# A change to a kernel

A Trainium2 kernel in raw Bass. Each change is traced through the code before it is run; then its result is given, and at the end why.

## The inputs

From the reference program:

~~~python
D_MODEL = 1024
BATCH = 1
SEQ = 256
DEPTH = 2
N_MIXERS = 4
N_PER_MIXER = tuple((DEPTH - m + N_MIXERS - 1) // N_MIXERS for m in range(N_MIXERS))
PLE_DIM = 256
ROPE_THETA = 10000.0
EPS = 1e-6
Q_BLOCK = 128
D_FF = (-((-8 * D_MODEL) // 3) + 255) // 256 * 256
GLA_HEADS = 4
GLA_DK = D_MODEL // 2
GLA_DV = D_MODEL
GLA_HK = GLA_DK // GLA_HEADS
GLA_HV = GLA_DV // GLA_HEADS
GLA_RANK = 16
GLA_TAU = 16.0
GLA_CHUNK = 64
GLA_IN = 2 * GLA_DK + 2 * GLA_DV + 2 * GLA_RANK
DIFF_HEAD_DIM = 64
DIFF_HEADS = D_MODEL // (2 * DIFF_HEAD_DIM)
DIFF_IN = 3 * D_MODEL
SSD_D_INNER = 2 * D_MODEL
SSD_HEAD_DIM = 64
SSD_HEADS = SSD_D_INNER // SSD_HEAD_DIM
SSD_GROUPS = 8
SSD_STATE = 128
SSD_CONV = 5
SSD_CHUNK = 128
SSD_CONV_DIM = SSD_D_INNER + 2 * SSD_GROUPS * SSD_STATE
SSD_IN = SSD_D_INNER + SSD_CONV_DIM + 2 * SSD_HEADS
DIL_PAIRS = ((128, 1), (512, 4), (2048, 16))
DIL_GROUPS = len(DIL_PAIRS)
DIL_HEADS = 16
DIL_HEAD_DIM = 64
DIL_WIDTH = DIL_HEADS * DIL_HEAD_DIM
def setup_inputs(seed=0):
    out = dict(first_inputs(seed))
    for name, value in second_inputs(seed + 1).items():
        if name != "x":
            out[name + "_2"] = value
    return out
def setup_inputs(seed=0):
    import zlib
    import numpy as np
    out = dict(_drawn_inputs(seed))
    spreads = {}
    factors = {'ple_norm': 4.369,
     'gla_b_gate_f': 8.0,
     'gla_b_gate_b': 8.0,
     'diff_lam_q1': 4.683,
     'diff_lam_k1': 6.922,
     'diff_lam_q2': 3.745,
     'diff_lam_k2': 6.36,
     'norm_g_2': 4.069,
     'q_norm_g_2': 8.0,
     'k_norm_g_2': 8.0}
    for name, (base, spread) in spreads.items():
        noise = np.random.default_rng([zlib.crc32(name.encode()), seed]).standard_normal(out[name].shape)
        drawn = base * np.exp(spread * noise) if base else spread * noise
        out[name] = jnp.asarray(drawn.astype(out[name].dtype))
    for name, factor in factors.items():
        out[name] = (out[name] * factor).astype(out[name].dtype)
    return out
~~~

## The kernel

This version passes the check below. Parts that the changes do not touch are left out, as marked.

~~~python
import math
from contextlib import ExitStack
import numpy as np
import concourse.bass as bass
from concourse import mybir
from concourse.alu_op_type import AluOpType as ALU
F32 = mybir.dt.float32
F32R = mybir.dt.float32r
U32 = mybir.dt.uint32
ACT = mybir.ActivationFunctionType
AXX = mybir.AxisListType.X
P = 128
SEQ, D = 256, 1024
TT = SEQ // P
KT = D // P
NW = 512
EPS = 1e-6
FF = (-((-8 * D) // 3) + 255) // 256 * 256
FKT = FF // P
FT = FF // 256
PLE = 256
HALF = D // 2
GLA_H, GLA_HK, GLA_HV, GLA_C, GLA_R = 4, 128, 256, 64, 16
GLA_K = GLA_H * GLA_HK
DF_H, DF_HD = 8, 64
LAMBDA_INIT = 0.8 - 0.6 * math.exp(-0.3)
MB_H, MB_HD = 16, 64
CONV_K = 3
IN, OUT = KT // 2, [KT // 4] * 4
LAYER = [IN] * FT + [FKT // 2] * 2 + [IN, 1] * 2
TILES = [1] + [IN] * 6 + [IN] * 2 + LAYER
GLA_IN, GLA_OUT, FFN_IN0 = 0, 7, 9
# ... lines 33 to 41 stand in the diff
TILES += [IN] * 8 + [IN] * 2
CV_OUT = CV_IN + 8
MB_IN = CV_OUT + 2
TILES += [IN] * 8 + OUT
MB_OUT = MB_IN + 8
END = [0]
for _n in TILES:
# ... lines 49 to 51 left out
AHEAD = 6
def plan(first, tiles, steps):
    base = END[first]
# ... lines 55 to 67 stand in the diff
    _steps.setdefault(_u, []).append(_step)
MB_PLAN = plan(MB_IN, 8, _steps)
MB_QK = (0, 1, 3, 4)
C_NORM, C_GLA, C_DF, C_QG, C_KG, C_CONV, N_COLS = 0, 64, 66, 67, 68, 69, 69 + KT * CONV_K
K_ID, K_TRI, K_MASK, K_COS, K_SIN, K_DIST, N_CONST = 0, 128, 384, 640, 768, 896, 896 + 384
R_GQ, R_GK, R_LAM, N_ROWS = 0, 128, 256, 512
T_BANKS = (4, 5, 6, 7)
class Count:
    def __init__(self, sem):
        self.sem, self.value, self.turn, self.rate = sem, {}, None, {}
    def up(self, name, by=1):
        self.value[name] = self.value.get(name, 0) + by
        return self.value[name]
    def wait(self, eng, name, value):
        if self.turn is not None:
            eng.wait_ge(self.sem(name), self.turn * self.rate[name] + value)
        elif value > 0:
            eng.wait_ge(self.sem(name), value)
    def enter(self, turn, rate):
        self.turn, self.rate, self.before = turn, rate, dict(self.value)
# ... lines 88 to 93 left out
def build(nc, stream, x, p, cols_d, rows_d, consts_d, wgate_d, out):
    ctx = ExitStack()
    with ctx:
        def sb(name, shape, dt=F32, scope=ctx):
            return scope.enter_context(nc.sbuf_tensor(name, shape, dt))
        sems = {}
        def sem(name):
            if name not in sems:
                sems[name] = ctx.enter_context(nc.semaphore(name))
            return sems[name]
        bank = [ctx.enter_context(nc.psum_tensor(f"bank{b}", [P, NW], F32)) for b in range(8)]
# ... lines 105 to 108 left out
        X = (sb("x_hi", [P, KT, SEQ], F32R), sb("x_lo", [P, KT, SEQ], F32R))
        Y = (sb("y_hi", [P, KT, SEQ], F32R), sb("y_lo", [P, KT, SEQ], F32R))
        PT = (sb("p_hi", [P, 2, SEQ], F32R), sb("p_lo", [P, 2, SEQ], F32R))
        p_tok = sb("p_tok", [P, 2, TT, PLE])
        cols = sb("cols", [P, N_COLS])
# ... lines 114 to 119 left out
        neg_half = sb("neg_half", [P, 16])
        rstd_q = sb("rstd_q", [P, TT])
        ident = consts[:, K_ID:K_ID + P]
# ... lines 123 to 127 left out
        qkT = sb("gla_qkT", [P, 2, GLA_H * SEQ], scope=s)
# ... lines 129 to 152 left out
        sig = sb("ple_gate", [P, TT, NW], scope=s)
        gated = sb("ple_gated", [P, TT, NW], scope=s)
        s.close()
# ... lines 156 to 173 stand in the diff
        cu = sb("cv_u", [P, 2, SEQ + CONV_K - 1], scope=s)
        cc = sb("cv_c", [P, 4, SEQ], scope=s)
        s.close()
        s = phase()
        mtok = sb("mb_tok", [P, 2, TT, NW], scope=s)
        msq = sb("mb_sq", [P, TT, NW], scope=s)
# ... lines 180 to 183 left out
        mss = sb("mb_ss", [P, 3, TT * 8], scope=s)
# ... lines 185 to 193 left out
        def layer(n):
            return (FFN_IN0, FFN_OUT0, PLE0) if n == 0 else (FFN_IN1, FFN_OUT1, PLE1)
        @block.sync
        def _(sp):
# ... lines 198 to 212 left out
            for half in range(2):
                sp.wait_ge(sem("h_new"), 28 + 2 * (half + 1))
                sp.dma_start(out.rearrange("(t p) d -> p t d", p=P)[:, :, half * HALF:(half + 1) * HALF],
                             h[:, :, half * HALF:(half + 1) * HALF]).then_inc(sem("out_done"), 16)
            sp.wait_ge(sem("out_done"), 32)
# ... lines 218 to 232 stand in the diff
                    .then_inc(sem("pool_step"), 1)
                c.wait(pool, "pool_step", c.up("pool_step"))
                power(ms[:, j, 0, :], ms[:, j, 1, :], rstd[:, j, :], TT, 1.0 / D).then_inc(sem("rstd"), 1)
            nc.gpsimd.memset(neg_half[:, :], -0.5).then_inc(sem("pool_step"), 1)
            c.wait(pool, "pool_step", c.up("pool_step"))
            row_norm(0)
            pool.wait_ge(sem("rstd"), 1)
            nc.gpsimd.tensor_scalar(rstd_q[:, :], rstd[:, 0, :], GLA_HK ** -0.5, None, ALU.mult)\
                .then_inc(sem("rstd_q"), 1)
            pool.wait_ge(sem("gla_sq"), TT * GLA_H)
# ... lines 243 to 255 stand in the diff
                pool.wait_ge(sem("mb_ss"), TT * (t + 1))
                power(mss[:, 0, :], mss[:, 1, :], mss[:, 2, :], TT * 8, 1.0 / MB_HD).then_inc(sem("mb_rstd"), 1)
        @block.scalar
        def _(act):
            c = Count(sem)
            pos = [0]
            A = nc.scalar.activation
            def split_to(end):
                for u in range(pos[0], min(end, UNITS)):
                    c.wait(act, f"raw{u % RAW}", 16 * (u // RAW + 1))
                    if u >= RING:
                        c.wait(act, "w_used", u - RING + 1)
                    w = 256 if u == 0 else 2 * NW
                    A(whi[:, u % RING, 0:w], raw[:, u % RAW, 0:w], ACT.Copy).then_inc(sem("w_hi"), 1)
                pos[0] = max(pos[0], min(end, UNITS))
            def lhs_hi(dst, gain, banks):
                for b in banks:
                    c.wait(act, "lhs_filled", c.up("lhs_filled"))
                    kt = 2 * (b - T_BANKS[0])
                    for k in range(2):
                        scale = 1.0 if gain is None else gain(kt + k)
                        last = A(dst[0][:, kt + k, :], bank[b][:, k * SEQ:(k + 1) * SEQ], ACT.Copy, scale=scale)
# ... lines 278 to 283 stand in the diff
                for t in range(TT):
                    c.wait(act, "stats", c.value.get("stats", 0))
                    A(junk[:, :], h[:, t, half * HALF:(half + 1) * HALF], ACT.Square,
                      accum_out=stats[:, j, half, t:t + 1]).then_inc(sem("stats"), 1)
                    c.up("stats")
            def next_lhs(j, dst, tile):
# ... lines 290 to 296 left out
            def evacuate(tile, j, dst, width, signal, func=ACT.Copy, scale=None):
                split_to(END[tile + 1] + AHEAD)
                act.wait_ge(sem("rstd"), j + 1)
                c.wait(act, "w_used", END[tile + 1])
                for t in range(TT):
                    A(dst(t), bank[2 * (tile % 2) + t][:, 0:width], func,
                      scale=(scale if scale is not None else rstd[:, j, :])[:, t:t + 1]).then_inc(sem(signal), 1)
# ... lines 304 to 339 left out
            for g in range(4):
                act.wait_ge(sem("gla_head"), 2 * (g // 2) + 2)
                for k in range(2):
                    c.wait(act, "gla_sq", c.value.get("gla_sq", 0))
                    hd = 2 * (g // 2) + k
                    A(junk[:, 0:GLA_HV], bank[2 * (g % 2) + g // 2][:, k * GLA_HV:(k + 1) * GLA_HV], ACT.Square,
                      accum_out=oss[:, 0, (g % 2) * GLA_H + hd:(g % 2) * GLA_H + hd + 1]).then_inc(sem("gla_sq"), 1)
                    c.up("gla_sq")
            lhs_hi(Y, lambda kt: cols[:, C_GLA + kt % 2:C_GLA + kt % 2 + 1], T_BANKS)
# ... lines 349 to 355 stand in the diff
                    for k in range(TT):
                        A(sg[:, (t - tin) % 2, k, :], bank[2 * (t % 2) + k][:, 0:256], ACT.Silu,
                          scale=rstd[:, j, k:k + 1]).then_inc(sem("ffn_silu"), 1)
# ... lines 359 to 383 left out
                for half in range(2):
# ... lines 385 to 392 left out
                    if half == 0:
                        split_to(END[t + 2] + 2 + AHEAD)
                        lhs_hi(Y if src is X else X, norm_gain(j + 1), (4, 5))
                        squares(j + 1, 0)
                split_to(END[tple + 4] + 1 + AHEAD)
# ... lines 398 to 458 stand in the diff
                c.wait(act, "w_used", END[t + 1])
                for k in range(TT):
                    A(cact[:, (t - CV_IN) % 2, k, 0, :], bank[2 * (t % 2) + k][:, 2 * P:3 * P], ACT.Copy,
                      scale=rstd[:, 6, k:k + 1])
                    A(cact[:, (t - CV_IN) % 2, k, 1, :], bank[2 * (t % 2) + k][:, 3 * P:4 * P], ACT.Silu,
                      scale=rstd[:, 6, k:k + 1]).then_inc(sem("cv_act"), 1)
# ... lines 465 to 483 left out
                        act.wait_ge(sem("mb_ss"), TT * m)
                    act.wait_ge(sem("mb_in"), TT * (t + 1))
                    for k in range(TT):
                        A(msq[:, k, :], mtok[:, m % 2, k, :], ACT.Square).then_inc(sem("mb_sq"), 1)
# ... lines 488 to 526 left out
        def _(dve):
# ... lines 528 to 530 left out
            def split_to(end):
                for u in range(pos[0], min(end, UNITS)):
                    c.wait(dve, "w_hi", u + 1)
                    w = 256 if u == 0 else 2 * NW
                    V.tensor_tensor(wlo[:, u % RING, 0:w], raw[:, u % RAW, 0:w],
                                    whi[:, u % RING, 0:w].bitcast(F32), ALU.subtract).then_inc(sem("w_lo"), 1)
                pos[0] = max(pos[0], min(end, UNITS))
# ... lines 538 to 544 left out
                            .then_inc(sem("lhs"), 1)
# ... lines 546 to 550 left out
                    last.then_inc(sem("lhs"), 1)
            def norm_gain(j):
                return lambda kt: cols[:, C_NORM + j * KT + kt:C_NORM + j * KT + kt + 1]
            def residual(tile, half):
                split_to(END[tile + 1] + AHEAD - 2)
                c.wait(dve, "w_used", END[tile + 1])
                for t in range(TT):
                    V.tensor_tensor(h[:, t, half * HALF:(half + 1) * HALF], h[:, t, half * HALF:(half + 1) * HALF],
                                    bank[2 * (tile % 2) + t][:, :], ALU.add).then_inc(sem("h_new"), 1)
            def mixer_out(tile, j, dst):
                residual(tile, 0)
                split_to(END[tile + 1] + 2 + AHEAD)
# ... lines 563 to 568 stand in the diff
            V.memset(zT[32:33, :], 1.0).then_inc(sem("gla_ones"), 1)
            split_to(END[2] + AHEAD)
            dve.wait_ge(sem("gla_zT_filled"), 1)
            V.tensor_copy(zT[0:32, :], bank[4][0:32, 0:SEQ]).then_inc(sem("gla_zT"), 1)
            split_to(END[3] + AHEAD)
            for g in range(4):
                dve.wait_ge(sem("gla_ln"), g + 1)
                V.scalar_tensor_tensor(la[:, g % 2, (g // 2) * GLA_K:(g // 2 + 1) * GLA_K], bank[T_BANKS[g]][:, :],
                                       0.0, gtmp[:, g, :], ALU.min, ALU.subtract).then_inc(sem("gla_la"), 1)
# ... lines 578 to 641 left out
                def product(t):
                    split_to(END[t + 1] + AHEAD)
                    for k in range(TT):
                        c.wait(dve, "ffn_silu", c.up("ffn_silu"))
                        V.scalar_tensor_tensor(mid[:, (t - tin) % 2, k, :], bank[2 * (t % 2) + k][:, 256:512],
                                               rstd[:, j, k:k + 1], sg[:, (t - tin) % 2, k, :],
                                               ALU.mult, ALU.mult).then_inc(sem("ffn_mid"), 1)
# ... lines 649 to 692 left out
                                        gated[:, k, :], ALU.add).then_inc(sem("h_new"), 1)
# ... lines 694 to 700 left out
            for w in range(2):
                for m in range(2):
# ... lines 703 to 707 left out
                    V.tensor_tensor(rot[:, w, 1, :, lo + HD2:hi], sin[:, :, HD2:DF_HD],
                                    g[:, 0:HD2].unsqueeze(1).to_broadcast([P, TT, HD2]), ALU.mult)\
                        .then_inc(sem("df_rot"), 1)
            lrow = rows[:, R_LAM:R_LAM + 4 * DF_HD].rearrange("p (a b e) -> p a b e", a=2, b=2)
            V.tensor_tensor(do[:, 0, 0:2 * DF_HD].rearrange("p (a e) -> p a e", a=2),
                            lrow[:, :, 0, :], lrow[:, :, 1, :], ALU.mult).then_inc(sem("df_lam"), 1)
            dve.wait_ge(sem("df_lam"), 1)
            V.tensor_reduce(lam[:, 0:2], do[:, 0, 0:2 * DF_HD].rearrange("p (a e) -> p a e", a=2), AXX, ALU.add)\
                .then_inc(sem("df_lam"), 1)
            def head_sums(t, sq, ss, sig_sq, sig_ss):
                dve.wait_ge(sem(sig_sq), TT * (t + 1))
                for k in range(TT):
                    V.tensor_reduce(ss[:, 0, k * 8:(k + 1) * 8], sq[:, k, :].rearrange("p (a e) -> p a e", a=8),
                                    AXX, ALU.add).then_inc(sem(sig_ss), 1)
            def head_unit(t, tok, ss, sig_rstd, signal):
                dve.wait_ge(sem(sig_rstd), t + 1)
                for k in range(TT):
# ... lines 725 to 743 stand in the diff
                                                   sn[:, m, u, :].unsqueeze(1).to_broadcast([P, 4, HD2]), ALU.mult)
                    last.then_inc(sem("df_swap"), 1)
                    dve.wait_ge(sem("df_swap"), TT * t + k + 1)
# ... lines 747 to 806 stand in the diff
                split_to(END[t + 1] + AHEAD)
                for k in range(TT):
                    c.wait(dve, "cv_act", c.up("cv_act"))
                    for m in range(2):
                        src = bank[2 * (t % 2) + k][:, (1 - m) * P:(2 - m) * P]
# ... lines 812 to 821 left out
                def step(ins):
                    ins.then_inc(sem("cv_step"), 1)
                    c.wait(dve, "cv_step", c.up("cv_step"))
# ... lines 825 to 878 left out
            def mb_y(g):
                dve.wait_ge(sem("mb_o"), 2 * (g + 1))
                dve.wait_ge(sem("mb_in"), TT * (7 + g))
                V.tensor_tensor(mz[:, :, g * NW:(g + 1) * NW], mz[:, :, g * NW:(g + 1) * NW],
                                mo[:, :, g * NW:(g + 1) * NW], ALU.mult).then_inc(sem("mb_y"), 1)
            for u, step, arg in MB_PLAN:
                split_to(u + AHEAD)
                if step == "sums":
                    head_sums(arg, msq, mss, "mb_sq", "mb_ss")
                elif step == "unit":
                    head_unit(arg, mtok, mss, "mb_rstd", "mb_unit")
                elif step == "scores":
                    mb_max(arg)
                elif step == "av" and arg % 4 == 3:
# ... lines 893 to 901 left out
        def _(pe):
# ... lines 903 to 905 left out
            def claim(b):
                if b in free:
                    c.wait(pe, *free[b])
            def product(tile, lhs, signal, kt0=0, need=None, hooks=(), width=NW, by=1, beside=None, part=None):
                pair = 2 * (tile % 2)
                hooks = dict(hooks)
                n = TILES[tile]
                for k in range(n):
                    if beside is not None:
                        beside(END[tile] + k)
                    if k in hooks:
                        hooks[k]()
                    if k == 0 and part != 1:
                        claim(pair)
                        claim(pair + 1)
                    if need is not None and need[k] is not None:
                        c.wait(pe, *need[k])
                    u = END[tile] + k
                    c.wait(pe, "w_lo", u + 1)
                    each = 2 if width == NW else KT
                    for t in range(TT):
                        for kk in range(each):
                            kt = kt0 + 2 * k + kk
# ... lines 929 to 938 left out
            def lhs_T(src, banks):
                need = []
                for b in banks:
                    claim(b)
                    for k in range(2):
                        for t in range(TT):
                            kt = 2 * (b - T_BANKS[0]) + k
# ... lines 946 to 949 left out
                    need.append(free[b])
                return need
# ... lines 952 to 962 stand in the diff
                product(tile + 1, lhs, signal, hooks=[(2, lambda: got.extend(h_T(0, version)))])
                return got
            pe.wait_ge(sem("consts_in"), 16)
            pe.wait_ge(sem("x_in"), 16)
            need = lhs_T(h, T_BANKS)
# ... lines 968 to 1137 left out
                c.up("h_new", 4)
                return half1
            half = ffn(0, X, got)
# ... lines 1141 to 1205 stand in the diff
                claim(b)
                for m in range(2):
                    for tt in range(TT):
# ... lines 1209 to 1292 left out
def _units(w, tiles):
    k = w.shape[0]
    return np.concatenate([w[:, t].reshape(k // 256, 2, P, NW).transpose(0, 2, 1, 3).reshape(k // 256, P, 2 * NW)
                           for t in tiles])
def _plain(n):
    return [slice(t, t + NW) for t in range(0, n, NW)]
def _ordered(width, *tiles):
    return [slice(t * width, (t + 1) * width) for t in tiles]
def _parts(w):
    return np.concatenate([_units(w[k:k + HALF], _plain(D)) for k in (0, HALF)])
# ... lines 1303 to 1309 left out
    up = same & (i[:, None] <= i[None, :])
    down = same & (i[:, None] >= i[None, :])
    strict = same & (i[:, None] > i[None, :])
    half = DF_HD // 2
# ... lines 1314 to 1322 left out
def kernel(**inputs):
# ... lines 1324 to 1330 left out
    def layer(n):
        gate, proj = _units(a["ple_w_gate"][n], _plain(D)), _units(a["ple_w_proj"][n], _plain(D))
        return [_units(a["ffn_w_in"][n], _grouped(2 * FF, 2, 256)), _units(a["ffn_w_out"][n], _plain(D)),
# ... lines 1334 to 1340 stand in the diff
             a["ple_norm"][1], a["norm_g_2"][0], a["norm_g_2"][1]]
    cols = np.concatenate(
        [g.reshape(-1, P).T for g in norms + [a["gla_g_out"][0], a["diff_g_sub"][0]]]
# ... lines 1344 to 1360 left out
~~~

## The check

Each version is built for the chip and then run in the instruction-level simulator with its race detector on. The run must end, and the outputs must be finite and agree with the reference within bounds. A version can fail by a data race, a semaphore race, a deadlock, NaN or inf, wrong values, a read of memory that it has not written, or a refusal by the build. The simulator fills memory that was never written with NaN and refuses most reads of bytes that still belong to an earlier tile. The race detector takes semaphore waits and drains, with what follows from them, as order. Queue order serves between TensorE's matmuls and transposes, except in the row-tile case below; on another engine it does not order a compute instruction's write after an earlier compute instruction's read, whatever the distance. It also counts as data races, when nothing orders them, two engines on one PSUM bank and 32-partition quadrant, reads included; two matmuls from different row tiles of one tiling mode into one bank and quadrant; and two Pool instructions in which different Q7 cores both read or both write the same 16 partitions, the cores being counted from each operand's start partition. A wait on an engine's compute instruction covers its earlier compute instructions. Most reads of SBUF or PSUM bytes last written under another tensor's name are refused, padding included.

## Change 1, to the kernel above

~~~diff
--- before.py
+++ after.py
@@ -33,9 +33,9 @@
 FFN_OUT0 = FFN_IN0 + FT
 PLE0 = FFN_OUT0 + 2
 DF_IN = PLE0 + 4
-TILES += [IN] * 6 + [IN] * 2 + LAYER
+TILES += [IN] * 6 + OUT + LAYER
 DF_OUT = DF_IN + 6
-FFN_IN1 = DF_OUT + 2
+FFN_IN1 = DF_OUT + 4
 FFN_OUT1 = FFN_IN1 + FT
 PLE1 = FFN_OUT1 + 2
 CV_IN = PLE1 + 4
@@ -55,13 +55,31 @@
     found = [(base + u, 1, n, step, arg) for u, row in steps.items() for n, (step, arg) in enumerate(row)]
     found += [(END[first + t + 1], 2, 0, "tile", t) for t in range(tiles)]
     return [(u, step, arg) for u, _, _, step, arg in sorted(found, key=lambda x: x[:3])]
+_steps = {1: [("second", 0)], 17: [], 18: []}
+for _n, _u in enumerate(((5, 6, 8), (8, 10, 13), (13, 15, 17), (18, 16, 18))):
+    for _step, _at in zip(("sums", "rope", "qkT"), _u):
+        _steps.setdefault(_at, []).append((_step, _n))
+_steps.setdefault(21, []).extend([("av", _h) for _h in range(4)] + [("osq", 0)])
+_steps.setdefault(25, [])
+for _h in range(DF_H):
+    _u = 14 + _h if _h < 4 else 15 + _h
+    for _step, _at in (("scores", _u), ("soft", _u + 1), ("aT", _u + 2)):
+        _steps.setdefault(_at, []).append((_step, _h))
+_steps.setdefault(22, []).append(("osums", 0))
+_steps.setdefault(23, []).append(("norm", 0))
+_steps.setdefault(24, []).append(("half", 0))
+_steps[25].extend([("av", _h) for _h in range(4, DF_H)] + [("osq", 1)])
+_steps.setdefault(26, []).append(("osums", 1))
+_steps.setdefault(27, []).append(("norm", 1))
+_steps.setdefault(28, []).append(("half", 1))
+DF_PLAN = plan(DF_IN, 6, _steps)
 _steps = {1: [("second", 0)]}
 for _h in range(MB_H):
     _u = 12 + _h if _h < 8 else 16 + _h
     _pT = _u + (3 if _h < 12 else 2)
     for _step, _at in (("scores", _u), ("exp", _u + 1), ("pT", _pT), ("av", _pT + (2 if _h < 14 else 1))):
         _steps.setdefault(_at, []).append((_step, _h))
-for _n, _u in enumerate(((4, 6, 7), (8, 10, 11), (17, 19, 20), (20, 22, 23))):
+for _n, _u in enumerate(((4, 6, 8), (8, 10, 12), (17, 19, 20), (20, 22, 23))):
     for _step, _at in zip(("sums", "unit", "qkT"), _u):
         _steps.setdefault(_at, []).append((_step, _n))
 for _u, _step in ((29, ("z", 0)), (31, ("half", 0)), (34, ("z", 1)), (35, ("half", 1))):
@@ -156,18 +174,18 @@
         s = phase()
         dtok = sb("df_tok", [P, 2, TT, NW], scope=s)
         dsq = sb("df_sq", [P, TT, NW], scope=s)
-        dm2 = sb("df_m2", [P, TT, NW], scope=s)
+        dp = sb("df_p", [P, 2, 2, TT, SEQ], scope=s)
+        daT = sb("df_aT", [P, 4, NW], scope=s)
+        dm2 = sb("df_m2", [P, NW], scope=s)
         dT = sb("df_qkT", [P, 2, DF_H, SEQ], scope=s)
         dv = sb("df_v", [P, TT, D], scope=s)
         do = sb("df_o", [P, TT, D], scope=s)
         rot = sb("df_rot", [P, 2, 2, TT, P], scope=s)
         dss = sb("df_ss", [P, 3, TT * 8], scope=s)
-        dstat = sb("df_stat", [P, 2, 16], scope=s)
+        dqr = sb("df_q_rstd", [P, 2, TT * 8], scope=s)
+        dstat = sb("df_stat", [P, DF_H, 16], scope=s)
         lam = sb("df_lam", [P, 8], scope=s)
         s.close()
-        dp = dtok[:, :, :, :].rearrange("p a t n -> p (a t n)").rearrange("p (b c q k) -> p b c q k", b=2, c=2, q=TT)
-        da = dsq[:, :, :].rearrange("p b (q k) -> p b q k", q=TT)
-        daT = dm2
         s = phase()
         cact = sb("cv_act", [P, 2, TT, 2, P], scope=s)
         cprod = sb("cv_prod", [P, 2, TT, 2, P], scope=s)
@@ -218,15 +236,12 @@
         @block.gpsimd
         def _(pool):
             c = Count(sem)
-            def power(src, mean, dst, n, scale, gain=None):
-                nc.gpsimd.tensor_scalar(mean, src, scale, EPS, ALU.mult, ALU.add).then_inc(sem("pool_step"), 1)
+            def step(ins):
+                ins.then_inc(sem("pool_step"), 1)
                 c.wait(pool, "pool_step", c.up("pool_step"))
-                last = nc.gpsimd.tensor_tensor(dst, mean, neg_half[:, 0:n], ALU.pow)
-                if gain is not None:
-                    last.then_inc(sem("pool_step"), 1)
-                    c.wait(pool, "pool_step", c.up("pool_step"))
-                    last = nc.gpsimd.tensor_scalar(dst, dst, gain, None, ALU.mult)
-                return last
+            def power(src, mean, dst, n, scale, eps=EPS):
+                step(nc.gpsimd.tensor_scalar(mean, src, scale, eps, ALU.mult, ALU.add))
+                return nc.gpsimd.tensor_tensor(dst, mean, neg_half[:, 0:n], ALU.pow)
             def row_norm(j):
                 pool.wait_ge(sem("stats"), 4 * (j + 1))
                 nc.gpsimd.tensor_tensor(ms[:, j, 0, :], stats[:, j, 0, :], stats[:, j, 1, :], ALU.add)\
@@ -243,13 +258,23 @@
             power(oss[:, 0, :], oss[:, 1, :], oss[:, 2, :], TT * GLA_H, 1.0 / GLA_HV).then_inc(sem("gla_rstd"), 1)
             for j in (1, 2, 3):
                 row_norm(j)
-            for t in range(4):
-                pool.wait_ge(sem("df_ss"), TT * (t + 1))
-                power(dss[:, 0, :], dss[:, 1, :], dss[:, 2, :], TT * 8, 1.0 / DF_HD).then_inc(sem("df_rstd"), 1)
+            for m in range(4):
+                pool.wait_ge(sem("df_ss"), TT * (m + 1))
+                dst, by = (dqr[:, m // 3, :], DF_HD ** 0.5) if m in (0, 3) else (dss[:, 2, :], 1.0)
+                power(dss[:, 0, :], dss[:, 1, :], dst, TT * 8, by * by / DF_HD, by * by * EPS)\
+                    .then_inc(sem("df_rstd"), 1)
             for g in range(2):
+                r0 = dstat[:, 4 * g:4 * g + 4, 12:14].rearrange("p a q -> p q a")
+                view = [dss[:, n, 0:8].rearrange("p (q a) -> p q a", q=TT) for n in range(3)]
+                pool.wait_ge(sem("df_recip"), 2 * 4 * (g + 1))
+                if g:
+                    pool.wait_ge(sem("df_y"), 1)
+                step(nc.gpsimd.tensor_tensor(view[1], r0, r0, ALU.mult))
                 pool.wait_ge(sem("df_oss"), TT * (g + 1))
-                power(dss[:, 0, 0:8], dss[:, 1, 0:8], dss[:, 2, 0:8], 8, 1.0 / (2 * DF_HD), 1.0 - LAMBDA_INIT)\
-                    .then_inc(sem("df_orstd"), 1)
+                step(nc.gpsimd.tensor_tensor(view[0], view[0], view[1], ALU.mult))
+                by = 1.0 / (1.0 - LAMBDA_INIT)
+                step(power(dss[:, 0, 0:8], dss[:, 1, 0:8], dss[:, 2, 0:8], 8, by * by / (2 * DF_HD), by * by * EPS))
+                nc.gpsimd.tensor_tensor(view[2], view[2], r0, ALU.mult).then_inc(sem("df_orstd"), 1)
             for j in (4, 5, 6, 7):
                 row_norm(j)
             for t in range(4):
@@ -278,6 +303,13 @@
                     last.then_inc(sem("lhs_hi"), 1)
             def norm_gain(j):
                 return lambda kt: cols[:, C_NORM + j * KT + kt:C_NORM + j * KT + kt + 1]
+            def mixer_lhs(j, dst, out):
+                split_to(END[out + 4] - 1 + AHEAD + 1)
+                lhs_hi(dst, norm_gain(j), (4, 5))
+                squares(j, 0)
+                split_to(END[out + 4] + 1 + AHEAD)
+                lhs_hi(dst, norm_gain(j), (6, 7))
+                squares(j, 1)
             def squares(j, half):
                 if j:
                     act.wait_ge(sem("h_new"), 4 * (j - 1) + 2 * (half + 1))
@@ -349,7 +381,10 @@
             def ffn(n, src):
                 tin, tout, tple = layer(n)
                 j = 3 * n + 1
-                next_lhs(j, src, tin - 2)
+                if n == 0:
+                    next_lhs(j, src, tin - 2)
+                else:
+                    mixer_lhs(j, src, tin - 4)
                 def tile(t):
                     split_to(END[t + 1] + AHEAD)
                     c.wait(act, "w_used", END[t + 1])
@@ -398,61 +433,68 @@
                 lhs_hi(Y if src is X else X, norm_gain(j + 1), (6, 7))
                 squares(j + 1, 1)
             ffn(0, X)
-            for t in range(6):
-                dst = (lambda k, t=t: dtok[:, t % 2, k, :]) if t < 4 else \
-                    (lambda k, t=t: dv[:, k, (t - 4) * NW:(t - 3) * NW])
-                split_to(END[DF_IN + t] + 1 + AHEAD)
-                if 2 <= t < 4:
+            def df_tile(t):
+                if t >= 4:
+                    evacuate(DF_IN + t, 3, lambda k: dv[:, k, (t - 4) * NW:(t - 3) * NW], NW, "df_in")
+                    return
+                if t >= 2:
                     act.wait_ge(sem("df_T_filled"), 2 * (t - 1))
-                if t >= 2:
-                    for b in range(2):
-                        g = 2 * (t - 2) + b
-                        act.wait_ge(sem("df_T_filled"), g + 1)
-                        hd = 4 * ((t - 2) % 2) + 2 * b
-                        A(dT[:, (t - 2) // 2, hd:hd + 2, :],
-                          bank[T_BANKS[g % 4]][:, :].rearrange("p (a s) -> p a s", a=2), ACT.Copy)\
-                            .then_inc(sem("df_T"), 1)
-                evacuate(DF_IN + t, 3, dst, NW, "df_in")
-                if t < 4:
-                    if t:
-                        act.wait_ge(sem("df_ss"), TT * t)
-                    act.wait_ge(sem("df_in"), TT * (t + 1))
-                    for k in range(TT):
-                        A(dsq[:, k, :], dtok[:, t % 2, k, :], ACT.Square).then_inc(sem("df_sq"), 1)
+                evacuate(DF_IN + t, 3, lambda k: dtok[:, t % 2, k, :], NW, "df_in")
+                if t:
+                    act.wait_ge(sem("df_ss"), TT * t)
+                act.wait_ge(sem("df_in"), TT * (t + 1))
+                for k in range(TT):
+                    A(dsq[:, k, :], dtok[:, t % 2, k, :], ACT.Square).then_inc(sem("df_sq"), 1)
+            def df_qkT(t):
+                for b in range(2):
+                    act.wait_ge(sem("df_T_filled"), 2 * t + b + 1)
+                    hd = 4 * (t // 2) + 2 * b
+                    A(dT[:, (0, 1, 1, 0)[t], hd:hd + 2, :], bank[6 + b][:, :].rearrange("p (a s) -> p a s", a=2),
+                      ACT.Copy).then_inc(sem("df_T"), 1)
             def df_exp(hd):
-                act.wait_ge(sem("df_max"), 3 * (hd + 1))
                 if hd >= 2:
-                    act.wait_ge(sem("df_a"), 2 * (hd - 1))
+                    act.wait_ge(sem("df_aT_filled"), hd - 1)
                 for m in range(2):
+                    act.wait_ge(sem("df_max"), 4 * hd + 2 * (m + 1))
                     for q in range(TT):
-                        A(dp[:, hd % 2, m, q, :], bank[T_BANKS[2 * (hd % 2) + m]][:, q * SEQ:(q + 1) * SEQ], ACT.Exp,
-                          scale=DF_HD ** -0.5, bias=dstat[:, hd % 2, 4 + 2 * m + q:5 + 2 * m + q],
-                          accum_out=dstat[:, hd % 2, 8 + 2 * m + q:9 + 2 * m + q]).then_inc(sem("df_exp"), 1)
+                        col = q * 8 + 2 * (hd % 4) + m
+                        A(dp[:, hd % 2, m, q, :], bank[4 + m][:, q * SEQ:(q + 1) * SEQ], ACT.Exp,
+                          scale=dqr[:, hd // 4, col:col + 1], bias=dstat[:, hd, 4 + 2 * m + q:5 + 2 * m + q],
+                          accum_out=dstat[:, hd, 8 + 2 * m + q:9 + 2 * m + q]).then_inc(sem("df_exp"), 1)
             def df_copy(hd):
                 act.wait_ge(sem("df_aT_filled"), hd + 1)
-                if hd >= 2:
-                    act.wait_ge(sem("df_av"), hd - 1)
-                A(daT[:, hd % 2, :], bank[hd % 2][:, :], ACT.Copy).then_inc(sem("df_aT"), 1)
-            act.wait_ge(sem("df_lam"), 2)
-            A(lam[:, 2:4], lam[:, 0:2], ACT.Exp).then_inc(sem("df_lamexp"), 1)
-            df_exp(0)
-            for hd in range(DF_H):
-                if hd + 1 < DF_H:
-                    df_exp(hd + 1)
-                df_copy(hd)
-                if hd % 4 == 3:
-                    act.wait_ge(sem("df_av"), hd + 1)
-                    g = hd // 4
-                    for q in range(TT):
-                        A(do[:, q, g * NW:(g + 1) * NW], bank[2 + q][:, :], ACT.Copy).then_inc(sem("df_o"), 1)
-            for g in range(2):
-                act.wait_ge(sem("df_a"), 2 * DF_H)
-                act.wait_ge(sem("df_o"), TT * (g + 1))
+                if hd >= 4:
+                    act.wait_ge(sem("df_av"), hd - 3)
+                A(daT[:, hd % 4, :], bank[6][:, :], ACT.Copy).then_inc(sem("df_aT"), 1)
+            def df_out(hd):
+                act.wait_ge(sem("df_av"), hd + 1)
+                A(do[:, :, (hd - 1) * P:(hd + 1) * P], bank[7 - hd // 2 % 2][:, :].rearrange("p (q n) -> p q n", q=TT),
+                  ACT.Copy).then_inc(sem("df_o"), 1)
+            def df_osq(g):
+                act.wait_ge(sem("df_ss"), TT * 4)
+                act.wait_ge(sem("df_o"), 2 * (g + 1))
                 if g:
                     act.wait_ge(sem("df_oss"), TT * g)
                 for q in range(TT):
                     A(dsq[:, q, :], do[:, q, g * NW:(g + 1) * NW], ACT.Square).then_inc(sem("df_osq"), 1)
-            lhs_hi(X, lambda kt: cols[:, C_DF:C_DF + 1], T_BANKS)
+            act.wait_ge(sem("df_lam"), 2)
+            A(lam[:, 2:4], lam[:, 0:2], ACT.Exp).then_inc(sem("df_lamexp"), 1)
+            for u, step, arg in DF_PLAN:
+                split_to(u + AHEAD + 1)
+                if step == "tile":
+                    df_tile(arg)
+                elif step == "qkT":
+                    df_qkT(arg)
+                elif step == "scores":
+                    df_exp(arg)
+                elif step == "aT":
+                    df_copy(arg)
+                elif step == "av" and arg % 2 == 1:
+                    df_out(arg)
+                elif step == "osq":
+                    df_osq(arg)
+                elif step == "half":
+                    lhs_hi(X, lambda kt: cols[:, C_DF:C_DF + 1], (4, 5) if arg == 0 else (6, 7))
             ffn(1, Y)
             def conv_tile(t):
                 split_to(END[t + 1] + AHEAD)
@@ -563,6 +605,13 @@
                 lhs_lo(dst, norm_gain(j), (4, 5))
                 residual(tile + 1, 1)
                 split_to(END[tile + 2] + 1 + AHEAD)
+                lhs_lo(dst, norm_gain(j), (6, 7))
+            def parts_out(out, j, dst):
+                residual(out + 2, 0)
+                split_to(END[out + 4] - 1 + AHEAD)
+                lhs_lo(dst, norm_gain(j), (4, 5))
+                residual(out + 3, 1)
+                split_to(END[out + 4] + 1 + AHEAD)
                 lhs_lo(dst, norm_gain(j), (6, 7))
             dve.wait_ge(sem("cols_in"), 16)
             lhs_lo(X, norm_gain(0), T_BANKS)
@@ -725,19 +774,19 @@
                     x3 = tok[:, t % 2, k, :].rearrange("p (a e) -> p a e", a=8)
                     V.tensor_tensor(x3, x3, ss[:, 2, k * 8:(k + 1) * 8].unsqueeze(2).to_broadcast([P, 8, NW // 8]),
                                     ALU.mult).then_inc(sem(signal), 1)
-            dve.wait_ge(sem("df_rot"), 4)
-            for t in range(4):
-                split_to(END[DF_IN + t + 1] + AHEAD)
-                head_sums(t, dsq, dss, "df_sq", "df_ss")
-                split_to(END[DF_IN + t + 1] + AHEAD + 1)
-                head_unit(t, dtok, dss, "df_rstd", "df_unit")
-                w = t // 2
+            def df_rope(t):
+                w = (0, 1, 1, 0)[t]
+                if w:
+                    head_unit(t, dtok, dss, "df_rstd", "df_unit")
+                else:
+                    dve.wait_ge(sem("df_sq"), TT * (t + 1))
                 for k in range(TT):
                     xt = dtok[:, t % 2, k, :]
                     x4 = xt.rearrange("p (a u e) -> p a u e", a=8, u=2)
-                    m4 = dm2[:, k, :].rearrange("p (a u e) -> p a u e", a=8, u=2)
+                    m4 = dm2[:, :].rearrange("p (a u e) -> p a u e", a=8, u=2)
                     sn = rot[:, w, 1, k, :].rearrange("p (m u e) -> p m u e", m=2, u=2)
-                    dve.wait_ge(sem("df_unit"), TT * t + k + 1)
+                    if w:
+                        dve.wait_ge(sem("df_unit"), TT * (t - 1) + k + 1)
                     for u in range(2):
                         for m in range(2):
                             last = V.tensor_tensor(m4[:, m:8:2, u, :], x4[:, m:8:2, 1 - u, :],
@@ -747,60 +796,70 @@
                     V.tensor_tensor(xt.rearrange("p (a e) -> p a e", a=4), xt.rearrange("p (a e) -> p a e", a=4),
                                     rot[:, w, 0, k, :].unsqueeze(1).to_broadcast([P, 4, P]), ALU.mult)\
                         .then_inc(sem("df_cos"), 1)
-                for k in range(TT):
                     dve.wait_ge(sem("df_cos"), TT * t + k + 1)
-                    V.tensor_tensor(dtok[:, t % 2, k, :], dtok[:, t % 2, k, :], dm2[:, k, :], ALU.add)\
-                        .then_inc(sem("df_rope"), 1)
-            split_to(END[DF_IN + 6] + AHEAD - 2)
-            dve.wait_ge(sem("df_lamexp"), 1)
-            V.tensor_tensor(lam[:, 4:5], lam[:, 3:4], lam[:, 2:3], ALU.subtract).then_inc(sem("df_lam"), 1)
-            dve.wait_ge(sem("df_lam"), 3)
-            V.tensor_scalar(lam[:, 5:6], lam[:, 4:5], LAMBDA_INIT, None, ALU.subtract).then_inc(sem("df_lam"), 1)
-            dve.wait_ge(sem("df_lam"), 4)
+                    V.tensor_tensor(xt, xt, dm2[:, :], ALU.add).then_inc(sem("df_rope"), 1)
+                    dve.wait_ge(sem("df_rope"), TT * t + k + 1)
+            def df_lambda():
+                dve.wait_ge(sem("df_lamexp"), 1)
+                V.tensor_tensor(lam[:, 4:5], lam[:, 3:4], lam[:, 2:3], ALU.subtract).then_inc(sem("df_lam"), 1)
+                dve.wait_ge(sem("df_lam"), 3)
+                V.tensor_scalar(lam[:, 5:6], lam[:, 4:5], LAMBDA_INIT, None, ALU.subtract).then_inc(sem("df_lam"), 1)
+                dve.wait_ge(sem("df_lam"), 4)
             def df_max(hd):
-                stt = dstat[:, hd % 2, :]
-                if hd >= 2:
-                    dve.wait_ge(sem("df_recip"), 2 * (hd - 1))
+                stt = dstat[:, hd, :]
+                factors = dqr[:, hd // 4, :].rearrange("p (q a m) -> p q a m", q=TT, a=4)
+                if hd % 4 == 0:
+                    dve.wait_ge(sem("df_rstd"), (1, 4)[hd // 4])
                 for m in range(2):
                     dve.wait_ge(sem("df_scores"), 2 * hd + m + 1)
-                    V.tensor_reduce(stt[:, 2 * m:2 * m + 2],
-                                    bank[T_BANKS[2 * (hd % 2) + m]][:, :].rearrange("p (q k) -> p q k", q=TT),
+                    V.tensor_reduce(stt[:, 2 * m:2 * m + 2], bank[4 + m][:, :].rearrange("p (q k) -> p q k", q=TT),
                                     AXX, ALU.max).then_inc(sem("df_max"), 1)
-                dve.wait_ge(sem("df_max"), 3 * hd + 2)
-                V.tensor_scalar(stt[:, 4:8], stt[:, 0:4], -DF_HD ** -0.5, None, ALU.mult).then_inc(sem("df_max"), 1)
-            def df_a(hd):
-                stt = dstat[:, hd % 2, :]
+                    dve.wait_ge(sem("df_max"), 4 * hd + 2 * m + 1)
+                    V.scalar_tensor_tensor(stt[:, 4 + 2 * m:6 + 2 * m], stt[:, 2 * m:2 * m + 2], -1.0,
+                                           factors[:, :, hd % 4, m], ALU.mult, ALU.mult).then_inc(sem("df_max"), 1)
+            def df_soft(hd):
+                stt = dstat[:, hd, :]
                 dve.wait_ge(sem("df_exp"), 4 * (hd + 1))
                 V.reciprocal(stt[:, 12:16], stt[:, 8:12]).then_inc(sem("df_recip"), 1)
                 dve.wait_ge(sem("df_recip"), 2 * hd + 1)
-                V.tensor_scalar(stt[:, 0:2], stt[:, 14:16], lam[:, 5:6], None, ALU.mult).then_inc(sem("df_recip"), 1)
+                V.scalar_tensor_tensor(stt[:, 0:2], stt[:, 14:16], lam[:, 5:6], stt[:, 8:10], ALU.mult, ALU.mult)\
+                    .then_inc(sem("df_recip"), 1)
                 dve.wait_ge(sem("df_recip"), 2 * hd + 2)
                 for q in range(TT):
-                    V.tensor_scalar(dp[:, hd % 2, 1, q, :], dp[:, hd % 2, 1, q, :], stt[:, q:q + 1], None, ALU.mult)\
-                        .then_inc(sem("df_p1"), 1)
-                if hd >= 2:
-                    dve.wait_ge(sem("df_aT_filled"), hd - 1)
-                for q in range(TT):
-                    dve.wait_ge(sem("df_p1"), TT * hd + q + 1)
-                    V.scalar_tensor_tensor(da[:, hd % 2, q, :], dp[:, hd % 2, 0, q, :], stt[:, 12 + q:13 + q],
-                                           dp[:, hd % 2, 1, q, :], ALU.mult, ALU.add).then_inc(sem("df_a"), 1)
-            df_max(0)
-            for hd in range(DF_H):
-                if hd + 1 < DF_H:
-                    df_max(hd + 1)
-                df_a(hd)
-            for g in range(2):
+                    V.scalar_tensor_tensor(dp[:, hd % 2, 0, q, :], dp[:, hd % 2, 1, q, :], stt[:, q:q + 1],
+                                           dp[:, hd % 2, 0, q, :], ALU.mult, ALU.add).then_inc(sem("df_a"), 1)
+            def df_osums(g):
                 dve.wait_ge(sem("df_osq"), TT * (g + 1))
+                if g:
+                    dve.wait_ge(sem("df_orstd"), g)
                 for q in range(TT):
                     V.tensor_reduce(dss[:, 0, q * 4:(q + 1) * 4], dsq[:, q, :].rearrange("p (a e) -> p a e", a=4),
                                     AXX, ALU.add).then_inc(sem("df_oss"), 1)
+            def df_y(g):
                 dve.wait_ge(sem("df_orstd"), g + 1)
-                for q in range(TT):
-                    o3 = do[:, q, g * NW:(g + 1) * NW].rearrange("p (a e) -> p a e", a=4)
-                    V.tensor_tensor(o3, o3, dss[:, 2, q * 4:(q + 1) * 4].unsqueeze(2).to_broadcast([P, 4, P]),
-                                    ALU.mult).then_inc(sem("df_y"), 1)
-            lhs_lo(X, lambda kt: cols[:, C_DF:C_DF + 1], T_BANKS)
-            mixer_out(DF_OUT, 4, Y)
+                o4 = do[:, :, g * NW:(g + 1) * NW].rearrange("p q (a e) -> p q a e", a=4)
+                f4 = dss[:, 2, 0:8].rearrange("p (q a) -> p q a", q=TT)
+                V.tensor_tensor(o4, o4, f4.unsqueeze(3).to_broadcast([P, TT, 4, P]), ALU.mult)\
+                    .then_inc(sem("df_y"), 1)
+            dve.wait_ge(sem("df_rot"), 4)
+            df_lambda()
+            for u, step, arg in DF_PLAN:
+                split_to(u + AHEAD)
+                if step == "sums":
+                    head_sums(arg, dsq, dss, "df_sq", "df_ss")
+                elif step == "rope":
+                    df_rope(arg)
+                elif step == "scores":
+                    df_max(arg)
+                elif step == "soft":
+                    df_soft(arg)
+                elif step == "osums":
+                    df_osums(arg)
+                elif step == "norm":
+                    df_y(arg)
+                elif step == "half":
+                    lhs_lo(X, lambda kt: cols[:, C_DF:C_DF + 1], (4, 5) if arg == 0 else (6, 7))
+            parts_out(DF_OUT, 4, Y)
             ffn(1, Y)
             V.memset(cu[:, :, 0:CONV_K - 1], 0.0).then_inc(sem("cv_pad"), 1)
             def conv_product(t):
@@ -952,11 +1011,14 @@
             def h_T(half, version):
                 pe.wait_ge(sem("h_new"), 4 * (version - 1) + 2 * (half + 1))
                 return lhs_T(h, (4, 5) if half == 0 else (6, 7))
-            def parts(tile, lhs, need, beside):
+            def parts(tile, lhs, need, beside, version=None):
+                got = []
                 for part in range(2):
                     for t in range(2):
+                        hooks = [(1, lambda: got.extend(h_T(0, version)))] if version and part == t == 1 else ()
                         product(tile + 2 * part + t, lhs, "h_new" if part else None, kt0=4 * part, part=part,
-                                need=need[2 * part:] if t == 0 else None, beside=beside)
+                                need=need[2 * part:] if t == 0 else None, beside=beside, hooks=hooks)
+                return got
             def chained(tile, lhs, signal, version, need=None, hooks=()):
                 got = []
                 product(tile, lhs, signal, need=need, hooks=hooks)
@@ -1141,65 +1203,70 @@
             def df_T(t):
                 pe.wait_ge(sem("df_rope"), TT * (t + 1))
                 for b in range(2):
-                    g = 2 * t + b
-                    claim(T_BANKS[g % 4])
+                    claim(6 + b)
                     for k in range(2):
                         for tt in range(TT):
-                            last = T.transpose(bank[T_BANKS[g % 4]][:, k * SEQ + tt * P:k * SEQ + (tt + 1) * P],
+                            last = T.transpose(bank[6 + b][:, k * SEQ + tt * P:k * SEQ + (tt + 1) * P],
                                                dtok[:, t % 2, tt, (2 * b + k) * P:(2 * b + k + 1) * P], ident)
                     last.then_inc(sem("df_T_filled"), 1)
-                    free[T_BANKS[g % 4]] = ("df_T", g + 1)
-            more = list(half) + [None, None]
-            def df_second():
-                more[2:4] = h_T(1, 3)
-            product(DF_IN, Y, "df_in", need=more, hooks=[(1, df_second)])
-            product(DF_IN + 1, Y, "df_in")
-            for t in range(2, 6):
-                product(DF_IN + t, Y, "df_in", hooks=[(1, lambda t=t: df_T(t - 2))])
+                    free[6 + b] = ("df_T", 2 * t + b + 1)
             def df_scores(hd):
+                if hd % 4 == 0:
+                    pe.wait_ge(sem("df_T"), 4 * (hd // 4 + 1))
                 for m in range(2):
-                    b = T_BANKS[2 * (hd % 2) + m]
-                    claim(b)
+                    claim(4 + m)
                     r = slice(m * DF_HD, (m + 1) * DF_HD)
                     for q in range(TT):
-                        last = T.matmul(bank[b][:, q * SEQ:(q + 1) * SEQ], dT[r, 0, hd, q * P:(q + 1) * P],
+                        last = T.matmul(bank[4 + m][:, q * SEQ:(q + 1) * SEQ], dT[r, 0, hd, q * P:(q + 1) * P],
                                         dT[r, 1, hd, :], start=True, stop=True)
                     last.then_inc(sem("df_scores"), 1)
-                    free[b] = ("df_exp", 4 * hd + 2 * (m + 1))
+                    free[4 + m] = ("df_exp", 4 * hd + 2 * (m + 1))
             def df_aT(hd):
                 pe.wait_ge(sem("df_a"), TT * (hd + 1))
-                claim(hd % 2)
+                claim(6)
                 for k in range(TT):
                     for q in range(TT):
-                        last = T.transpose(bank[hd % 2][:, k * SEQ + q * P:k * SEQ + (q + 1) * P],
-                                           da[:, hd % 2, q, k * P:(k + 1) * P], ident)
+                        last = T.transpose(bank[6][:, k * SEQ + q * P:k * SEQ + (q + 1) * P],
+                                           dp[:, hd % 2, 0, q, k * P:(k + 1) * P], ident)
                 last.then_inc(sem("df_aT_filled"), 1)
-                free[hd % 2] = ("df_aT", hd + 1)
+                free[6] = ("df_aT", hd + 1)
             def df_av(hd):
                 pe.wait_ge(sem("df_aT"), hd + 1)
+                b = 7 - hd // 2 % 2
+                if hd % 4 == 0:
+                    pe.wait_ge(sem("df_in"), TT * (5 + hd // 4))
+                if hd % 2 == 0:
+                    claim(b)
                 for q in range(TT):
-                    if hd % 4 == 0:
-                        claim(2 + q)
                     for k in range(TT):
-                        last = T.matmul(bank[2 + q][:, (hd % 4) * P:(hd % 4 + 1) * P],
-                                        daT[:, hd % 2, k * SEQ + q * P:k * SEQ + (q + 1) * P],
+                        last = T.matmul(bank[b][:, q * SEQ + (hd % 2) * P:q * SEQ + (hd % 2 + 1) * P],
+                                        daT[:, hd % 4, k * SEQ + q * P:k * SEQ + (q + 1) * P],
                                         dv[:, k, hd * P:(hd + 1) * P], start=k == 0, stop=k == TT - 1)
-                    if hd % 4 == 3:
-                        free[2 + q] = ("df_o", TT * (hd // 4) + q + 1)
                 last.then_inc(sem("df_av"), 1)
-            pe.wait_ge(sem("df_T"), 8)
-            pe.wait_ge(sem("df_in"), 12)
-            df_scores(0)
-            df_scores(1)
-            for hd in range(DF_H):
-                df_aT(hd)
-                if hd + 2 < DF_H:
-                    df_scores(hd + 2)
-                df_av(hd)
-            pe.wait_ge(sem("df_y"), 4)
-            need = lhs_T(do, T_BANKS)
-            got = chained(DF_OUT, X, "h_new", 4, need=need)
-            half = ffn(1, Y, got)
+                if hd % 2 == 1:
+                    free[b] = ("df_o", hd // 2 + 1)
+            df_half0, df_halves = list(half) + [None, None], [None] * 4
+            def df_beside(u):
+                for at, step, arg in DF_PLAN:
+                    if at != u:
+                        continue
+                    if step == "second":
+                        df_half0[2:4] = h_T(1, 3)
+                    elif step == "qkT":
+                        df_T(arg)
+                    elif step == "scores":
+                        df_scores(arg)
+                    elif step == "aT":
+                        df_aT(arg)
+                    elif step == "av":
+                        df_av(arg)
+                    elif step == "half":
+                        pe.wait_ge(sem("df_y"), arg + 1)
+                        df_halves[2 * arg:2 * arg + 2] = lhs_T(do, (4, 5) if arg == 0 else (6, 7))
+            product(DF_IN, Y, "df_in", need=df_half0, beside=df_beside)
+            for t in range(1, 6):
+                product(DF_IN + t, Y, "df_in", beside=df_beside)
+            half = ffn(1, Y, parts(DF_OUT, X, df_halves, df_beside, 4))
             def cv_T(t):
                 b = T_BANKS[(t - CV_IN) % 2]
                 c.wait(pe, "cv_prod", TT * (t - CV_IN + 1))
@@ -1334,7 +1401,7 @@
                 gate[:KT // 2], proj[:1], gate[KT // 2:], proj[1:]]
     stream = np.concatenate(
         [first, _units(gla, _plain(3 * D)), _units(a["gla_w_out"][0], _plain(D))] + layer(0)
-        + [_units(a["diff_w_in"][0], _plain(3 * D)), _units(a["diff_w_out"][0], _plain(D))] + layer(1)
+        + [_units(a["diff_w_in"][0], _ordered(NW, 0, 2, 3, 1, 4, 5)), _parts(a["diff_w_out"][0])] + layer(1)
         + [_units(a["conv_w_in_2"][0], _grouped(4 * D, 4, P)), _units(a["conv_w_out_2"][0], _plain(D)),
            _units(a["attn_w_in_2"][0], _ordered(NW, 0, 2, 4, 1, 3, 5, 6, 7)), _parts(a["attn_w_out_2"][0])])
     norms = [a["norm_mix"][0], a["norm_ffn"][0], a["ple_norm"][0], a["norm_mix"][1], a["norm_ffn"][1],
~~~

### Trace

1. The diff in order:
- DF output becomes `OUT` (four tiles of 2 units) and `FFN_IN1` becomes `DF_OUT + 4`.
- `DF_PLAN` is new; one MB qkT pair moves to 8 and 12.
- `dp`, `daT` and `dm2` get their own buffers; `dqr` is new; `dstat` has 8 slots.
- Pool: `power` takes `eps`; q statistics go to `dqr`; the output statistics fold in `r0`.
- ACT: `mixer_lhs` is new, and `df_*` steps are driven by the plan.
- DVE: `parts_out` and plan steps are new; q rope loses `head_unit`.
- PE: `parts` gains `version`; DF work moves into `beside`.
- Host: column order is 0,2,3,1,4,5, and the output weight goes through `_parts`.

2. Do the tiles and weights agree? The column order gives q0, k0, k1, q1, v0, v1. `dT[:, (0, 1, 1, 0)[t], hd:hd + 2, :]` with `hd = 4 * (t // 2) + 2 * b` places q heads 0-3, k 0-3, k 4-7, q 4-7. The output is 4 tiles of 2 units, 8 in all, as for the former 2 tiles of 4. `_parts` gives both column tiles for K rows 0-511, then both for 512-1023, matching `kt0=4 * part`. This agrees.

3. Is the arithmetic the same? For q, by = 8, so (64(mean+eps))^-0.5 = rstd/8, the old factor `DF_HD ** -0.5` included. The column `q * 8 + 2 * (hd % 4) + m` matches the `(q a m)` view. The softmax pair is p0 + lam·(s0/s1)·p1, missing a factor r0 = 1/s0. Pool multiplies the sum of squares by r0² and the final factor by r0. With by = 1/(1-LAMBDA_INIT) the result carries (1-LAMBDA_INIT). The values would be right.

4. `dstat` hazards: `df_soft` writes `stt[:, 0:2]` over the maxima. Their last reader raised `df_max`, ACT waited for 4hd+4, and DVE waits for `df_exp` 4(hd+1). That chain orders the overwrite. `dp` slot reuse waits for `df_aT_filled` hd-1, after the transpose that reads it, which itself follows `df_a`. Closed.

5. The plan rows by hand, relative to the DF base: n=0 gives sums 5, rope 6, qkT 8; n=1 gives 8, 10, 13; n=2 gives 13, 15, 17; n=3 gives sums 18, rope 16, qkT 18. Head 0 gives scores 14, soft 15, aT 16; head 2 has scores 16. Tiles sit at 4, 8, 12, 16, 20, 24 with rank 2, behind the steps of the same unit.

6. Who protects `dss[:, 0, :]` between sums 0 and sums 1? The removed DVE loop called `head_unit` for every t, with `dve.wait_ge(sem(sig_rstd), t + 1)`. Now `if w:` guards it, and for t=0 w is 0, so only `dve.wait_ge(sem("df_sq"), TT * (t + 1))` remains, a wait on ACT.
- DVE at unit 5: `head_sums(0)` writes `dss[:, 0, 0:16]`, `df_ss` reaches 2.
- Pool, m=0: waits for `df_ss` 2, then `tensor_scalar(mean, src, ...)` reads `dss[:, 0, :]` and the pow reads `dss[:, 1, :]`, raising `df_rstd` to 1.
- DVE at unit 6: rope 0 waits for `df_sq` 2 and its own `df_swap`, `df_cos` and `df_rope`.
- DVE at unit 8: `head_sums(1)` waits for `df_sq` 4 and writes `dss[:, 0, 0:16]` again.
The question is whether anything brings Pool's read before that write.

7. Indirect routes to that write: `df_sq` 4 comes from ACT's `df_tile(1)`, which waits for `rstd` 4, `w_used`, `df_ss` 2 and `df_in` 4. `rstd` 4 is an earlier Pool event, from `row_norm(3)`. `df_ss` 2 is DVE's own first sum and says nothing about Pool having read it. `df_qkT(0)` waits for PE, which waited for `df_rope`. DVE's `split_to` waits for `w_hi`. The first DVE wait on `df_rstd` is in rope 1 at unit 10; `df_max(0)` is at unit 14. `pool_step` is waited on only by Pool. So Pool's read of `dss[:, 0, :]` and DVE's second write of it are unordered: a data race.

8. The same removal reaches Pool itself. Pow 0 reads `dss[:, 1, :]` and raises only `df_rstd`; the m=1 `tensor_scalar` writes the same bytes after waiting for `df_ss` 4, which does not follow from `df_rstd` 1. The check does not take Pool's queue order for a write after an earlier read. This is a second unordered pair. For m=3 into g=0 the same holds: `df_recip` 8 comes from soft 3 at unit 18, ahead of `df_max(4)`'s wait for `df_rstd` 4 at 19.

9. Can the engines also stop? On DVE, row 16 is rope 3, then soft 1, then scores 2. Rope 3 waits for `df_sq` 8. On ACT, row 16 is `df_copy(0)`, `df_exp(2)`, then tile 3 by rank 2. Before tile 3, `df_sq` stands at 6. `df_exp(2)` waits for `df_max` 10, while heads 0 and 1 give 8; the next two come from `df_max(2)`, behind rope 3 on DVE. That is a cycle: DVE waits for tile 3's squares, and ACT waits for the maxima behind rope 3. It is certain too, but lies at unit 16, after the race at unit 8.

10. Remaining places. Banks 4 and 5 hold scores and transposes, 6 and 7 transposes and AV, and 0 to 3 the products; `claim` precedes each new fill shown. `df_av(0)` needs `df_in` 10, so tile 4 at unit 20, and av sits at 21, later in the plan. `dqr` is written before `df_max` waits for `df_rstd` 1 or 4. The ScalarE and VectorE operands in PSUM are reads only, and no Pool operand lies in PSUM, which the Trainium skill's PSUM page forbids for GpSimd.

11. Weighing: two faults hold on every schedule. The unordered reuse of `dss` occurs around `head_sums(1)`, while execution still advances; the cycle at unit 16 would stop the run later. With the detector on during the run, the race should be met first, with the hang as the rival if races were reported only for a run that ends.

Verdict before the run: it fails with a data race (chance of passing: 4 in 100).

### Result

The version failed with a data race.

~~~text
RaceCondition: Single-core race (core 0)
WRITE(df_ss) without proper synchronization with prior op READ(df_ss) which is Pool instruction #22, but this WRITE is only synchronized with Pool instructions through #21.
Prior Instruction I-149 :  PL TensorScalarPtr wait:S[df_ss]>=2 out=[dt.float32@df_ss_set+16:[[48, 128], [1, 16]]] in=[dt.float32@df_ss_set:[[48, 128], [1, 16]], 1, 0.000064] op0=AluOpType.mult reverse0=False op1=AluOpType.add reverse1=False apply_transpose=False is_tensor_scalar_addr=False is_scalar_tensor_tensor=False is_tensor_tensor_scan=False negate_second_output=False  update:S[pool_step]++1
Current Instruction I-2386 : DVE TensorReduce wait:S[df_sq]>=4 out=[dt.float32@df_ss_set:[[48, 128], [1, 8]]] in=[dt.float32@df_sq_set:[[1024, 128], [64, 8], [1, 64]]] op=AluOpType.add axis=AxisListType.X  update:S[df_ss]++1
~~~

## Trying a fix

Steps 6 and 7 found it: I-2386 is `head_sums(1)`, I-149 is Pool's read, #22 against #21. DVE must wait for `df_rstd` before each reuse. Steps 8 and 9, the late MB `qkT` behind `scores`, and `need[2 * part:]` copied before `half` fills it need mending too.

~~~diff
--- before.py
+++ after.py
@@ -57,5 +57,5 @@
     return [(u, step, arg) for u, _, _, step, arg in sorted(found, key=lambda x: x[:3])]
 _steps = {1: [("second", 0)], 17: [], 18: []}
-for _n, _u in enumerate(((5, 6, 8), (8, 10, 13), (13, 15, 17), (18, 16, 18))):
+for _n, _u in enumerate(((5, 6, 8), (8, 10, 13), (13, 15, 17), (18, 17, 18))):
     for _step, _at in zip(("sums", "rope", "qkT"), _u):
         _steps.setdefault(_at, []).append((_step, _n))
@@ -68,9 +68,9 @@
 _steps.setdefault(22, []).append(("osums", 0))
 _steps.setdefault(23, []).append(("norm", 0))
-_steps.setdefault(24, []).append(("half", 0))
+_steps.setdefault(23, []).append(("half", 0))
 _steps[25].extend([("av", _h) for _h in range(4, DF_H)] + [("osq", 1)])
 _steps.setdefault(26, []).append(("osums", 1))
 _steps.setdefault(27, []).append(("norm", 1))
-_steps.setdefault(28, []).append(("half", 1))
+_steps.setdefault(27, []).append(("half", 1))
 DF_PLAN = plan(DF_IN, 6, _steps)
 _steps = {1: [("second", 0)]}
@@ -80,5 +80,5 @@
     for _step, _at in (("scores", _u), ("exp", _u + 1), ("pT", _pT), ("av", _pT + (2 if _h < 14 else 1))):
         _steps.setdefault(_at, []).append((_step, _h))
-for _n, _u in enumerate(((4, 6, 8), (8, 10, 12), (17, 19, 20), (20, 22, 23))):
+for _n, _u in enumerate(((4, 6, 8), (8, 10, 11), (17, 19, 20), (20, 22, 23))):
     for _step, _at in zip(("sums", "unit", "qkT"), _u):
         _steps.setdefault(_at, []).append((_step, _n))
@@ -264,4 +264,5 @@
                 power(dss[:, 0, :], dss[:, 1, :], dst, TT * 8, by * by / DF_HD, by * by * EPS)\
                     .then_inc(sem("df_rstd"), 1)
+            pool.wait_ge(sem("df_rstd"), 4)
             for g in range(2):
                 r0 = dstat[:, 4 * g:4 * g + 4, 12:14].rearrange("p a q -> p q a")
@@ -847,4 +848,6 @@
                 split_to(u + AHEAD)
                 if step == "sums":
+                    if arg:
+                        dve.wait_ge(sem("df_rstd"), arg)
                     head_sums(arg, dsq, dss, "df_sq", "df_ss")
                 elif step == "rope":
~~~

Waiting for `df_rstd` at `arg` orders both Pool readers before the next sums; Pool's wait for 4 closes the handover to `g` = 0. Rope 3 at 17 follows tile 3, and heads 2 and 3 still advance. Halves at 23 and 27 fill `df_halves` before each slice, and MB's `qkT` at 11 precedes `scores` at 12. The risk is left-out weight-ring sizes, bank waits and reused phase memory; success is somewhat likelier than failure. Chance of passing: 66 in 100.

The patched version passed the check.

The run confirms that the patched version, not run on a chip, is free of the reported race. The patch cures it: DVE now waits for Pool's finished read. For sums 2 and 3 that wait repeats one already made by `head_unit`. The MB row at 11 takes back one number of the change and rests on the left-out `scores` body. The hunks for MB, `half`, rope 3 and Pool's wait were not tested alone.

## Why change 1 failed

The deciding rule comes from the check: semaphore waits, with what follows from them, are order, so a write over a shared buffer needs a wait that covers the other engine's read. Before the change, the wait inside `head_unit` ran for every tile and gave it. The Trainium skill's architecture page calls unsynchronised access to one memory a real hazard, so a chip is exposed too: a late Pool read would take tile 1's sums.

The trace in hindsight. The forecast was right. Steps 6 and 7 decided it: the removed wait, then each indirect route to `head_sums(1)`. The result settles that the race is met before the cycle of step 9. That cycle holds on recount: `df_exp(2)` waits for `df_max` 10 ahead of tile 3, whose squares rope 3 needs. The failing run did not report it, and the patched version lacks it, since rope 3 stands in row 17, behind scores 2 and tile 3. Step 8's Pool pairs were not reported either; the patched version orders the m=1 pair through the new wait before `head_sums`, and the g=0 pair through `pool.wait_ge(sem("df_rstd"), 4)`. The trace did not weigh two further points: `need[2 * part:]` is a copy taken before `beside` runs `half` at units 24 and 28, and MB's `scores` 0 stands ahead of `qkT` 1 in row 12. The second rests on left-out lines for its effect, and no run shows either alone.

To carry over. When a change makes a consumer step conditional, list the waits inside it and check, for the skipped case, what still orders another engine's read of a reused scratch buffer before its next write. When steps move into a shared per-unit plan, also compare the order within each row on every engine that walks it, and check that a list which a step fills is not copied before that step runs.
